# A change to a kernel

A Trainium2 kernel in raw Bass for eight cores. Each change is traced through the code before it is run; then its result is given, and at the end why.

## The inputs

From the reference program:

~~~python
D_MODEL = 2048
BATCH = 1
SEQ = 8192
DEPTH = 2
MEM_LEN = 256
HEAD_DIM = 128
N_MIX_HEADS = D_MODEL // HEAD_DIM
MEM_HEADS = 4
MEM_W = MEM_HEADS * HEAD_DIM
ATTN_GROUPS = ((128, 1), (512, 4), (2048, 16))
ATTN_HEADS = N_MIX_HEADS - MEM_HEADS
HEADS_PER_GROUP = ATTN_HEADS // len(ATTN_GROUPS)
ATTN_W = ATTN_HEADS * HEAD_DIM
ATTN_OUT_W = HEADS_PER_GROUP * HEAD_DIM
BLK = 128
SGU_GROUPS = ATTN_HEADS
SGU_GROUP_DIM = HEAD_DIM
SGU_W = SGU_GROUPS * SGU_GROUP_DIM
SGU_CHUNK = 128
ROT_DIM = HEAD_DIM // 4
ROPE_THETA = 500000.0
FFN_HIDDEN = ((8 * D_MODEL // 3 + 255) // 256) * 256
NORM_EPS = 1e-6
LN_EPS = 1e-5
NEG_INF = -1e30
kernel_name = 'hybrid_dilated_attn_gmlp_memory_trunk'
def setup_inputs(seed: int = 0) -> dict:
    key = jax.random.key(seed)
    ks = jax.random.split(key, 24)
    n_a = (DEPTH + 1) // 2
    n_b = DEPTH // 2
    def dense(k, shape, fan_in):
        return jax.random.normal(k, shape, jnp.float32) * (fan_in ** -0.5)
    def gain(k, shape):
        return 1.0 + 0.02 * jax.random.normal(k, shape, jnp.float32)
    def small(k, shape):
        return 0.02 * jax.random.normal(k, shape, jnp.float32)
    x = jax.random.normal(ks[0], (BATCH, SEQ, D_MODEL), jnp.float32)
    mem = jax.random.normal(ks[1], (BATCH, MEM_LEN, D_MODEL), jnp.float32)
    offset = jax.random.randint(ks[2], (BATCH, 1), 0, 4096, dtype=jnp.int32)
    positions = offset + jnp.arange(SEQ, dtype=jnp.int32)[None, :]
    return {
        'x': x,
        'mem': mem,
        'positions': positions,
        'mix_norm': gain(ks[3], (DEPTH, D_MODEL)),
        'mem_norm': gain(ks[4], (DEPTH, D_MODEL)),
        'w_mem_kv': dense(ks[5], (DEPTH, D_MODEL, 2 * MEM_W), D_MODEL),
        'ffn_norm': gain(ks[6], (DEPTH, D_MODEL)),
        'w_gate': dense(ks[7], (DEPTH, D_MODEL, FFN_HIDDEN), D_MODEL),
        'w_up': dense(ks[8], (DEPTH, D_MODEL, FFN_HIDDEN), D_MODEL),
        'w_down': dense(ks[9], (DEPTH, FFN_HIDDEN, D_MODEL), FFN_HIDDEN),
        'attn_w_in': dense(ks[10], (n_a, D_MODEL, 3 * ATTN_W + MEM_W), D_MODEL),
        'attn_w_out': dense(ks[11], (n_a, ATTN_OUT_W + MEM_W, D_MODEL), ATTN_OUT_W + MEM_W),
        'sgu_w_in': dense(ks[12], (n_b, D_MODEL, 2 * SGU_W + MEM_W), D_MODEL),
        'sgu_ln_g': gain(ks[13], (n_b, SGU_W)),
        'sgu_ln_b': small(ks[14], (n_b, SGU_W)),
        'sgu_w_spatial': dense(ks[15], (n_b, SGU_GROUPS, SGU_CHUNK, SGU_CHUNK), SGU_CHUNK),
        'sgu_b_spatial': gain(ks[16], (n_b, SGU_GROUPS, SGU_CHUNK)),
        'sgu_w_out': dense(ks[17], (n_b, SGU_W + MEM_W, D_MODEL), SGU_W + MEM_W),
        'final_norm': gain(ks[18], (D_MODEL,)),
    }
~~~

## The kernel

This version passes the check below. Parts that the changes do not touch are left out, as marked.

~~~python
import heapq
import numpy as np
import concourse.bass as bass
import concourse.mybir as mybir
from contextlib import ExitStack
from concourse.bass_utils import run_bass_kernel_spmd
F32 = mybir.dt.float32
BF16 = mybir.dt.bfloat16
F16 = mybir.dt.float16
I32 = mybir.dt.int32
AF = mybir.ActivationFunctionType
ALU = mybir.AluOpType
NCORES = 8
TOK = 1024
DM = 2048
FF = 5632
HALO = 2688
EPS = 1e-6
LN_EPS = 1e-5
KB = 1024
BASE = 16512
ENGS = ("pe", "act", "dve", "pool", "sp")
GR = 32
class Op:
    __slots__ = ("eng", "ins", "wr", "dur", "deps", "raw", "prio", "slot", "cnt", "pos", "start",
                 "end", "cons", "after", "follow", "nd", "lat", "tbl", "waits", "sig", "clk", "ready")
class Prog:
# ... lines 28 to 34 left out
        self.prio = 0.0
# ... lines 36 to 43 left out
    def op(self, eng, ins, rd=(), wr=(), dur=0.3, slot=None, lat=0.12, tbl=None, prio=None, after=()):
        o = Op()
        o.eng, o.dur, o.slot, o.lat, o.tbl = eng, dur, slot, lat, tbl
        o.ins = ins if isinstance(ins, list) else [ins]
        o.wr = wr
        self.prio += 1.0
        o.prio = self.prio if prio is None else prio
# ... lines 51 to 80 left out
        o.after = list(after)
# ... lines 82 to 201 left out
    def build(self):
# ... lines 203 to 212 left out
        with ExitStack() as es:
            sems = {e: es.enter_context(nc.semaphore("s_" + e)) for e in ENGS}
# ... lines 215 to 237 left out
def dvet(n, acc=1):
    return 0.16 + n / acc / 960.0
class Buf:
# ... lines 241 to 253 left out
    def r(self, lo=0, hi=None):
        hi = self.n if hi is None else hi
        return ("S", self.off + lo * self.es, self.off + hi * self.es)
    def r3(self, nb, stride, lo, hi):
        return [("S", self.off + (b * stride + lo) * self.es, self.off + (b * stride + hi) * self.es) for b in range(nb)]
# ... lines 259 to 265 left out
NFF = FF // 128
DGROUPS = [(0, 14), (14, 16), (30, 14)]
# ... lines 268 to 277 left out
def build():
    nc = bass.Bass("TRN2", target_bir_lowering=False)
    P = Prog(nc)
    def din(name, shape, dt=F32):
        return nc.dram_tensor(name, list(shape), dt, kind="ExternalInput").ap()
# ... lines 283 to 290 left out
    gfin_d = din("gfin", [128, DM])
# ... lines 292 to 294 left out
    w1 = din("w1", [14, 128, 4096])
    wo1 = din("wo1", [8, 128, 4096])
    wgu = din("wgu", [88, 128, 4096])
    wd = din("wd", [2, 128, NFF * DM])
    lngb_d = din("lngb", [128, 24])
    bsp_d = din("bsp", [128, 1536])
    wst_d = din("wst", [128, 1536])
    y = nc.dram_tensor("y", [TOK, DM], F32, kind="ExternalOutput").ap()
# ... lines 303 to 308 stand in the diff
    arenas = [(nc.alloc_sbuf_tensor_at(f"units{i}", [128, n], F16, offset=BASE + lo), lo)
              for i, (lo, n) in enumerate(((0, 24 * KB), (112 * KB, 46 * KB + 384)))]
    def unit_arena(off):
        return arenas[off >= 112 * KB]
    xs = sb("xs", 48 * KB, 64 * KB, F32)
    hT = sb("hT", 56 * KB, 32 * KB)
    hT16 = sb("hT16", 56 * KB, 32 * KB, F16)
    Vh = sb("Vh", 0, 4 * HALO * 2)
# ... lines 317 to 324 left out
    stg = [sb(f"stg{i}", o_ * KB, 16 * KB) for i, o_ in enumerate((160, 144, 88))]
# ... lines 326 to 330 left out
    tcm = sb("tcm", 100 * KB, 4 * KB, F32)
    attnT = sb("attnT", 156 * KB, 16 * KB)
    SA = [[sb(f"SA{i}_{c}", o_ * KB, 4 * KB, F16) for c, o_ in enumerate(oo)] for i, oo in enumerate(((0, 4), (32, 36), (96, 104)))]
    TA = {a_: sb(f"TA{a_}", a_ * KB, 8 * KB, F16) for a_ in (128, 136, 144)}
    snA = [sb(f"snA{i}", int(o_ * KB), 2 * KB, F32) for i, o_ in enumerate((201.5, 8, 40, 88, 90))]
    rot = [sb(f"rot{i}", (176 + 2 * i) * KB, 2 * KB, F32) for i in range(2)]
    rta = sb("rta", 180 * KB, 2 * KB, F32)
    rbf = [sb(f"rbf{i}", (42 + i) * KB, KB) for i in range(2)]
# ... lines 339 to 350 stand in the diff
    Btab = sb("Btab", 32 * KB, 6 * KB, F32)
    wsT = sb("wsT", 200 * KB, 3 * KB, F16)
    onesh = sb("onesh", 188 * KB, 256, F16)
    tV = [sb(f"tV{i}", o_ * KB, 4 * KB, F16) for i, o_ in enumerate((200, 184, 188))]
    tU = sb("tU", 40 * KB, 8 * KB, F16)
    snv = sb("snv", 152 * KB, 32 * KB, F32)
    snapU = [sb(f"snu{i}", (192 + 2 * i) * KB, 2 * KB, F32) for i in range(4)]
    ut = [sb(f"ut{i}", o_ * KB, KB, F16) for i, o_ in enumerate((203, 38, 39))]
    mkt = sb("mkt", 52 * KB, 2 * KB, F16)
    mvt = sb("mvt", 54 * KB, 2 * KB)
    memKTs = [sb("memKT0", 172 * KB, 2048), sb("memKT1", 184 * KB, 2048, F16)]
    memVs = [sb("memV0", 174 * KB, 2048), sb("memV1", 186 * KB, 2048)]
    pts = [[sb(f"pt{l}_{i}", o_ * KB + 1024 * i, 1024) for i in range(3 - l)] for l, o_ in enumerate((182, 188))]
# ... lines 364 to 384 left out
    psall = nc.alloc_psum_tensor("psall", [128, 8, 512], F32)
    def bank(b):
        return psall[:, b, :]
    def bankb(b):
        return psall[:, b, :].bitcast(F16)
    def PB(b):
        return ("P", b)
# ... lines 392 to 396 left out
    vbf_h = nc.alloc_sbuf_tensor_at("validbf", [128, 32], BF16, offset=BASE + small.off + 128)
# ... lines 398 to 401 left out
    def kreg(k):
        return ("K", k)
    stat_i = [0]
    def stat():
        i = stat_i[0] % 96
        stat_i[0] += 1
        return small[STAT0 + i:STAT0 + i + 1], ("K", "st%d" % i)
    def pe(ins, rd, wr, n, cnt=None, **kw):
        c = len(ins) if cnt is None else cnt
# ... lines 411 to 418 stand in the diff
        return P.op("pool", f, rd, wr, mb / 0.33, slot=slot, **kw)
    class Ring:
        order = (112, 120, 128, 136)
        n = 0
        bufs = {}
        gen = {}
        def load(self, src, half=False, at=None):
# ... lines 426 to 428 left out
            key = (at, half)
            if key not in self.bufs:
                self.bufs[key] = sb(f"ring{at}_{int(half)}", at * KB, 8 * KB, F16 if half else BF16)
# ... lines 432 to 441 left out
    def proj(b, n, mms, rd, split=2):
# ... lines 443 to 465 left out
    def rot_tables():
# ... lines 467 to 469 left out
        for which, dst in ((0, tabS), (1, tabC)):
            src = tang
            if which == 1:
                dve(lambda v: v.tensor_scalar(out=tcm.ap, in0=tang.ap, scalar1=float(np.pi / 2), scalar2=None, op0=ALU.add),
                    [tang.r()], [tcm.r()], 1024)
                src = tcm
# ... lines 476 to 493 left out
    def rot_group(rt, rb_, n, ca, sa, treg, outs, defer=0):
        ta, ro = rta.ap[:, 0:n], rt.ap[:, 0:n]
        pr = P.prio + defer if defer else None
        def dve(f, rd, wr, n, acc=1):
            return P.op("dve", f, rd, wr, dvet(n, acc), prio=pr)
# ... lines 499 to 502 left out
        for q, (dst, dreg, view) in enumerate(outs):
            src = view(rb_.ap[32 * q:32 * q + 32, 0:n])
# ... lines 505 to 509 left out
    def norm_T(src_of, n, g0, keep_rs=None, own=None, halo=None, stage=None):
        if stage is not None:
            sid, sg, step, base = stage[0], stage[1], n, 0
        elif own is None:
            sid = (0, 1, 2, 0, 1)[st_i[0]]
            st_i[0] += 1
            sg, step, base = stg[sid], n, 0
        else:
            sid, sg, step, base = 6 + own, hT, TOK, own * n
# ... lines 519 to 528 left out
        def front(after=(), pre=True):
# ... lines 530 to 606 left out
        if key not in held:
# ... lines 608 to 618 left out
        def vunit(tt, part=None):
# ... lines 620 to 662 left out
        st = {}
        q, cc = QUAD[bi]
        for nm, tab, rep in (("C", tabC, repC), ("S", tabS, repS)):
# ... lines 666 to 734 left out
        sr = [q[c].r() for q in SA]
        out, x, y_, op, rd, wr = {
            1: (s3[0], hq3(1, 0), hq3(1, 1), ALU.add, hreg(1, 0) + hreg(1, 1), [sr[0]]),
            2: (s3[1], s3[0], hq3(0, 0), ALU.subtract, [sr[0]] + hreg(0, 0), [sr[1]]),
            3: (hq3(1, 0), hq3(0, 0), hq3(1, 0), ALU.subtract, hreg(0, 0) + hreg(1, 0), hreg(1, 0)),
            4: (s3[2], hq3(0, 1), s3[1], ALU.subtract, hreg(0, 1) + [sr[1]], [sr[2]])}[which]
# ... lines 741 to 743 left out
    def piece0(src, kind, arg):
# ... lines 745 to 747 left out
        T = TA[144 if p == 1 else (128, 136)[p % 2]]
        X, Y = (0, 1) if p % 2 == 0 else (1, 0)
        st = {}
# ... lines 751 to 758 left out
        def prod(b, W, blk, mv, first, last):
            f, rg = mv
            for h in range(2):
                lo = blk * 1024 + h * 512
                pe([(lambda t, k=k: t.matmul(bank(b), W[blk * 1024 + k * 128:blk * 1024 + k * 128 + 128], f(k), start=(first and k == 0),
                                             stop=(last and k == 7), skip_group_check=True)) for k in range(h * 4, h * 4 + 4)],
                   [W.r(lo, lo + 512)] + rg, [PB(b)], 512)
# ... lines 766 to 811 left out
        def f1():
            prod(X, w, 0, hA(0, 0), True, False)
            st["s1"] = snapshot(X)
        def f2():
            prod(Y, w, 3, hA(1, 0), True, True)
            out(0, 0, bank(Y), PB(Y), st["s1"])
        def f3():
            prod(X, T, 2, sA(1), False, False)
            st["s2"] = snapshot(X)
        def f4():
            prod(Y, T, 1, hA(0, 1), True, False)
            st["s7"] = snapshot(Y)
        def f5():
            prod(X, T, 0, sA(0), False, False)
            out(1, 1, bank(X), PB(X), st["s7"])
        def f6():
            prod(Y, T, 3, hA(1, 1), False, True)
            out(0, 1, bank(Y), PB(Y), st["s2"])
        def f7():
            prod(X, w, 2, sA(2), False, True)
            out(1, 0, bank(X), PB(X), None)
            if kind == "qk":
                rt, rb_ = st["rt"]
                outs = [target(c, th, 32) for c in range(2) for th in range(2)]
                rot_group(rt, rb_, 512, tabC[0:512], tabS[0:512], [tabC.r(0, 512), tabS.r(0, 512)], outs, 24 if arg[1] < 2 else 0)
# ... lines 837 to 844 left out
        kind, th, n = XB[bi]
# ... lines 846 to 861 left out
    v_, k_ = halo_units(0, n0[2], n0[3])
    run(v_ + k_)
    n2, no0 = xnorm(2), xnorm(6)
    d2 = n2[0]()
    no0[0](after=d2[3:])
    v_, k_ = halo_units(1, n1[2], n1[3])
    interleave(v_ + k_, no0[1])
    n3, no1 = xnorm(3), xnorm(7)
    d3 = n3[0]()
    no1[0](after=d3[3:])
    v_, k_ = halo_units(2, n2[2], n2[3])
# ... lines 873 to 875 left out
    nm = norm_T(lambda qd: memT_d[:, qd * 1024:(qd + 1) * 1024], 256, 64, keep_rs=rsm, stage=(4, stgm))
    n5 = norm_T(x_src(5), 128, 0, halo=5, stage=(5, stg5))
    v_, k_ = halo_units(3, n3[2], n3[3])
# ... lines 879 to 886 left out
        sl = slice(k * 256, (k + 1) * 256)
# ... lines 888 to 890 left out
    PV, PK, PO = 0, 2 * HALO, 4 * HALO
    G3, G2 = 2048, 2560
    def park_halo(lo, hi):
        for buf, base, o_, nm_ in ((Vh, 0, PV, "v"), (KTh, 2 * HALO, PK, "k")):
# ... lines 895 to 903 left out
        for buf, base, o_, nm_ in ((Vh, VPOS[i] * HALO, PV, "v"), (KTh, i * HALO, PK, "k")):
            spdma(lambda q, buf=buf, base=base, o_=o_: q.dma_start(out=buf[base:base + HALO], in_=park[:, o_ + i * HALO:o_ + (i + 1) * HALO]),
                  [kreg("pk%s%d" % (nm_, lo)) for lo in (0, G3, G2)], [buf.r(base, base + HALO)], f"pl{nm_}{i}", 0.7)
        dst = Vo.ap.rearrange("p (g r) -> p g r", g=3)[:, :, VPOS[i] * 1024:VPOS[i] * 1024 + 1024]
        src = park[:, PO:PO + 6144].rearrange("p (g r) -> p g r", g=3)[:, :, i * 1024:i * 1024 + 1024]
# ... lines 909 to 918 left out
    v_, k_ = halo_units(4, n4[2], n4[3])
# ... lines 920 to 923 left out
    v_, k_ = halo_units(5, n5[2], n5[3])
# ... lines 925 to 930 left out
    for which in (1, 2, 4, 3):
# ... lines 932 to 942 left out
    def mem_attn(layer, m, q_ap, q_reg, dst, dst_regs, late=False):
# ... lines 944 to 972 left out
    def mem0(m, th, late=False):
# ... lines 974 to 1061 left out
        todo = [(0, [g1_item(-1), g1_item(0), g1_item(7)], (masks[0:512], 1, 512))]
# ... lines 1063 to 1078 left out
    def x_load(t, after=()):
# ... lines 1080 to 1136 left out
        lo = ((tok // 512 * 2 + k // 8) * 8 + k % 8) * 512 + tok % 512
        return slice(lo, lo + n)
    def hq_r(k, tok, n):
        sl = hq_(k, tok, n)
# ... lines 1141 to 1143 left out
    def norm_tile(xn, t, g0, early, lo, hi=2048):
# ... lines 1145 to 1160 left out
    def quads(c):
        cs = slice(c * 128, (c + 1) * 128)
        a11, a12, a21, a22 = (quarter(th, hf)[:, :, cs] for th in range(2) for hf in range(2))
        s1, s2, s4 = (S3[i][:, :, cs] for i in range(3))
        def hr(th, hf):
            return [hq_r(hf * 8 + k, th * 512 + cs.start, 128) for k in range(8)]
        def sr(i):
            return [Sq[i].r(k * 512 + cs.start, k * 512 + cs.stop) for k in range(8)]
        def tt(out, x, y_, op, rd, wr):
            dve(lambda v: v.tensor_tensor(out=out, in0=x, in1=y_, op=op), rd, wr, 1024, 2)
# ... lines 1171 to 1202 left out
    sg_i = [0]
    sn_i = [0]
    def hq(hf, th):
        return (lambda k: hTq[hq_(hf * 8 + k, th * 512, 512)],
                [hq_r(hf * 8 + k, th * 512, 512) for k in range(8)])
    def sq_(i):
        return (lambda k: Sq[i][k * 512:(k + 1) * 512], [Sq[i].r()])
    def ffn(layer, tiles_done, half_done):
        bufs = {}
        nl = [0]
        live = {}
        todo_ = []
        done_ = set()
        def pump():
            prog = True
            while prog:
                prog = False
                held_ = []
                for e in list(todo_):
                    key, lo, hi, req, fn = e
                    if all(r in done_ for r in req) and not any(a < hi and lo < b for a, b in live.values()) \
                            and not any(a < hi and lo < b for a, b in held_):
                        todo_.remove(e)
                        live[key] = (lo, hi)
                        done_.add(key)
                        fn()
                        prog = True
                    else:
                        held_.append((lo, hi))
        def want(key, buf, lo, hi, req, fn):
            r = buf.r(lo, hi)
            todo_.append((key, r[1], r[2], req, fn))
        def retire(*keys):
            for k in keys:
# ... lines 1237 to 1243 stand in the diff
                pooldma(lambda g_, rb=rb, src=wgu[layer * NFF + nl[0]]: g_.dma_start(out=rb.ap, in_=src), [], [rb.r()], f"f{rslot(nl[0])}", 2.1)
                nl[0] += 1
        def tsum(p):
            w, T = bufs[p], fT[p % 2]
            dve(lambda v: v.tensor_tensor(out=T[0:2048], in0=w[1024:3072], in1=w[0:2048], op=ALU.subtract),
                [w.r(0, 3072)], [T.r(0, 2048)], 2048, 2)
            dve(lambda v: v.tensor_tensor(out=T[2048:3072], in0=w[2048:3072], in1=T[0:1024], op=ALU.subtract),
                [w.r(2048, 3072), T.r(0, 1024)], [T.r(2048, 3072)], 1024, 2)
            dve(lambda v: v.tensor_tensor(out=T[3072:4096], in0=w[3072:4096], in1=T[2048:3072], op=ALU.subtract),
                [w.r(3072, 4096), T.r(2048, 3072)], [T.r(3072, 4096)], 1024, 2)
        def take(pool, ctr):
            ctr[0] += 1
            return pool[ctr[0] % len(pool)]
        up_i = [0]
        def steps(p):
            w, T = bufs[p], fT[p % 2]
            X, Y, V = {0: (0, 1, 6), 1: (3, 4, 7), 2: (2, 5, 1)}.get(p, ((0, 1, 2), (3, 4, 5))[p % 2])
            sb_ = fst[p % 4]
            def prod(b, W, blk, mv, first, last):
                f, rg = mv
                pe([(lambda t, k=k: t.matmul(bank(b), W[blk * 1024 + k * 128:blk * 1024 + k * 128 + 128], f(k),
                                             start=(first and k == 0), stop=(last and k == 7), skip_group_check=True)) for k in range(8)],
                   [W.r(blk * 1024, blk * 1024 + 1024)] + rg, [PB(b)], 512)
            def snapshot(b):
                s_ = take(snap, sn_i)
                act(lambda a: a.copy(out=s_.ap, in_=bank(b)), [PB(b)], [s_.r()], 512)
                return s_
            def hidden(th, g_src, g_reg, u):
                sg = take(sgb, sg_i)
                act(lambda a: a.activation(out=sg.ap, in_=g_src, func=AF.Silu), [g_reg], [sg.r()], 512, tbl="silu")
                so, sr = sb_[th * 512:th * 512 + 512], sb_.r(th * 512, th * 512 + 512)
                dve(lambda v: v.tensor_tensor(out=so, in0=u.ap, in1=sg.ap, op=ALU.mult), [u.r(), sg.r()], [sr], 512, 2)
            st = {}
            def f1():
                prod(X, w, 0, hq(0, 0), True, False)
                st["s1"] = snapshot(X)
            def f2():
                prod(Y, w, 3, hq(1, 0), True, True)
                u = st["u0"] = take(upb, up_i)
                s1 = st["s1"]
                dve(lambda v: v.tensor_tensor(out=u.ap, in0=bank(Y), in1=s1.ap, op=ALU.add), [PB(Y), s1.r()], [u.r()], 512)
# ... lines 1285 to 1291 left out
            def f3():
                prod(X, T, 2, sq_(1), False, False)
                st["s2"] = snapshot(X)
            def f4():
                prod(V, T, 1, hq(0, 1), True, False)
                st["s7"] = snapshot(V)
            def f5():
                prod(X, T, 0, sq_(0), False, False)
                g1 = snapshot(X)
                s7 = st["s7"]
                dve(lambda v: v.tensor_tensor(out=g1.ap, in0=g1.ap, in1=s7.ap, op=ALU.add), [g1.r(), s7.r()], [g1.r()], 512)
                st["g1"] = g1
            def f6():
                prod(V, T, 3, hq(1, 1), False, True)
                u = take(upb, up_i)
                s2, g1 = st["s2"], st["g1"]
                dve(lambda v: v.tensor_tensor(out=u.ap, in0=bank(V), in1=s2.ap, op=ALU.add), [PB(V), s2.r()], [u.r()], 512)
                hidden(1, g1.ap, g1.r(), u)
            def f7():
                prod(X, w, 2, sq_(2), False, True)
                hidden(0, bank(X), PB(X), st["u0"])
# ... lines 1313 to 1318 stand in the diff
        BS = {(n, k): sb(f"b{layer}_{n}_{k}", o_ * KB, DGROUPS[steps_[n][0]][1] * 512, F16) for n in range(6) for k, o_ in zip(BKEYS, BPLACE[layer][n])}
        def uq(u, G, kh, h):
            return [u.r(k * 256 + h * 128, k * 256 + h * 128 + 128) for k in range(kh * G // 2, (kh + 1) * G // 2)]
        def unit_want(g, tp):
            f0, G = DGROUPS[g]
            u, v_ = U[g, tp]
            n = G * 64
            a = u.ap.rearrange("p (e k h q) -> p e k h q", e=2, h=2, q=128)
            a11, a12, a21, a22 = a[:, 0, :, 0, :], a[:, 1, :, 0, :], a[:, 0, :, 1, :], a[:, 1, :, 1, :]
            s_ = [v_[i * n:(i + 1) * n].rearrange("p (k q) -> p k q", q=128) for i in range(3)]
            sr = [v_.r(i * n, (i + 1) * n) for i in range(3)]
# ... lines 1330 to 1347 stand in the diff
            G = DGROUPS[steps_[n][0]][1]
            w_ = G * 256
            base = DGROUPS[steps_[n][0]][0] * DM + steps_[n][1] * G * 1024
            def load(key):
# ... lines 1352 to 1359 stand in the diff
                for i in range(4):
                    sl = slice(i * c, (i + 1) * c)
                    dve(lambda v, sl=sl: v.tensor_tensor(out=o_[sl], in0=x[sl], in1=y_[sl], op=ALU.subtract),
                        [x.r(sl.start, sl.stop), y_.r(sl.start, sl.stop)], [o_.r(sl.start, sl.stop)], c, 2, prio=P.prio + 8 + 3 * i)
            def t2():
                sum_("B22", "T1", "T2")
                sum_("B22", "B12", "B12")
                done_.add((n, "T3"))
            for k in ("B11", "B12", "B22", "B21"):
                load(k)
            want((n, "T1"), BS[n, "T1"], 0, w_, [(n, "B11"), (n, "B12")], lambda: sum_("B12", "B11", "T1"))
            want((n, "T2"), BS[n, "T2"], 0, w_, [(n, "B22"), (n, "T1")], t2)
            want((n, "T4"), BS[n, "T4"], 0, w_, [(n, "B21"), (n, "T2")], lambda: sum_("B21", "T2", "T4"))
        set_i = [0]
        def dsets(n, tps):
            g, jp = steps_[n]
            G = DGROUPS[g][1]
# ... lines 1377 to 1381 left out
            def A(kh, h):
                return (lambda u, k: u[0][(kh * hG + k) * 256 + h * 128:(kh * hG + k) * 256 + h * 128 + 128], lambda u: uq(u[0], G, kh, h), "U")
            def S(i):
                o_ = i * hG * 128
                return (lambda u, k: u[1][o_ + k * 128:o_ + k * 128 + 128], lambda u: [u[1].r(o_, o_ + hG * 128)], f"U{i + 1}")
            def prod(b, a_, u, key, first, last):
                f, rg, _ = a_
                w = BS[n, key]
                pe([(lambda t, k=k: t.matmul(bank(b), f(u, k), w[k * 512:(k + 1) * 512], start=(first and k == 0), stop=(last and k == hG - 1),
                                             skip_group_check=True)) for k in range(hG)], [w.r()] + rg(u), [PB(b)], 512)
            j1, j2 = 2 * jp, 2 * jp + 1
            for i, (b, a_, key, first, last, dt, j) in enumerate((
# ... lines 1394 to 1397 left out
                for tp in tps:
                    if key == "B12":
                        assert (n, "T3") in done_
                    assert (n, key) in live and (a_[2], g, tp) in live, (n, tp, key, a_[2])
                    prod(banks[tp][b], a_, U[g, tp], key, first, last)
                    add_x(banks[tp][b], 2 * tp + dt, j)
                    if tp == 3:
                        retire((n, key))
                    if jp == 1 and i in (2, 4, 5, 6):
                        retire((("U2", "U1", "U", "U3")[(2, 4, 5, 6).index(i)], g, tp))
        def fits(*bufs_):
            for b in bufs_:
                r = b.r()
# ... lines 1411 to 1420 stand in the diff
                todo = [first[q][i] for q in range(3) for i in range(2)]
                todo += [lambda q=q, c=c: first[q][7](c) for c in range(4) for q in range(2)] + first[0][3:7]
# ... lines 1423 to 1428 stand in the diff
                        live["q", th, hf] = hTq.r((th * 2 + hf) * 4096, (th * 2 + hf + 1) * 4096)[1:]
                for i in range(3):
                    hold(("S", i), Sq[i])
                for i in range(4):
                    hold(("fr", i), fring[i])
                    hold(("fs", i), fst[i])
                for i in range(2):
                    hold(("ft", i), fT[i])
                for k, bl in (("sn", snap), ("up", upb), ("sg", sgb)):
                    for i, b in enumerate(bl):
                        hold((k, i), b)
                for k in range(14):
                    done_.add(("hid", DGROUPS[0][1] - 1))
                step_want(0)
                for tp in range(4):
                    unit_want(0, tp)
            if p == NFF - 2:
                break
# ... lines 1447 to 1453 stand in the diff
        for i, f in enumerate(zip(steps(NFF - 2)[0:7], steps(NFF - 1)[0:7])):
# ... lines 1455 to 1460 stand in the diff
        retire(*[("sn", i) for i in range(6)], *[("up", i) for i in range(4)], *[("sg", i) for i in range(3)])
        for g in range(3):
            done_.add(("hid", sum(DGROUPS[g]) - 1))
        pump()
        for n, (g, jp) in enumerate(steps_):
            if n + 1 < len(steps_):
                step_want(n + 1)
                if jp == 1:
                    for tp in range(4):
                        unit_want(g + 1, tp)
# ... lines 1471 to 1488 left out
        if tp in (1, 2):
# ... lines 1490 to 1505 left out
        for o_, x, y_ in (("T1", "B12", "B11"), ("T2", "B22", "T1"), ("B12", "B22", "B12"), ("T4", "B21", "T2")):
# ... lines 1507 to 1511 left out
        t0, st = ts[0], ts[1] - ts[0]
        ap = G1.ap.rearrange("p (t r) -> p t r", r=2048)[:, t0:t0 + st + 1:st, lo:lo + n]
        return ap, [G1.r(t * 2048 + lo, t * 2048 + lo + n) for t in ts]
    def v_unit(cb, B, pair):
        X, Y = vset[0] % 4, 4 + vset[0] % 2
        V = Y
        vset[0] += 1
        st = {}
        def A(hf, th):
            return (lambda k, t: hTq[hq_(hf * 8 + k, th * 512 + t * 128, 128)],
                    [hq_r(hf * 8 + k, th * 512 + t * 128, 128) for k in range(8) for t in pair])
        def S(i):
            return (lambda k, t: Sq[i][k * 512 + t * 128:k * 512 + t * 128 + 128], [Sq[i].r(k * 512 + t * 128, k * 512 + t * 128 + 128) for k in range(8) for t in pair])
        def prod(b, a_, key, first, last):
            f, rg = a_
            w, _, wr = B[key]
            for i, t in enumerate(pair):
                pe([(lambda e, k=k, i=i, t=t: e.matmul(bank(b)[:, i * 256:(i + 1) * 256], f(k, t), w(k), start=(first and i == 0 and k == 0),
                                             stop=(last and i == 1 and k == 7), skip_group_check=True)) for k in range(8)],
                   wr + rg, [PB(b)], 256)
        def snapshot(b):
# ... lines 1533 to 1535 left out
            rg = [snv.r(t * 1024 + 768, (t + 1) * 1024) for t in (2 * i, 2 * i + 1)]
# ... lines 1537 to 1540 left out
        def fin(dt, c):
            return g_tiles([t + 4 * dt for t in pair], cb * 512 + c * 256, 256)
# ... lines 1543 to 1549 left out
        def add(dst, a_, a_r, s_):
            dve(lambda v: v.tensor_tensor(out=dst[0], in0=a_, in1=s_[0], op=ALU.add), a_r + s_[1], dst[1], 512)
            gelu(dst, dst[0], dst[1])
        def f1():
            prod(X, A(0, 0), "B11", True, False)
            st["s1"] = snapshot(X)
        def f2():
            prod(Y, A(1, 0), "B21", True, True)
            add(fin(0, 0), two(bank(Y)), [PB(Y)], st["s1"])
        def f3():
            prod(X, S(1), "T2", False, False)
            st["s2"] = snapshot(X)
        def f4():
            prod(V, A(0, 1), "B12", True, False)
            st["s7"] = snapshot(V)
        def f5():
            prod(X, S(0), "T1", False, False)
            g1 = snapshot(X)
            add(fin(1, 1), g1[0], g1[1], st["s7"])
        def f6():
            prod(V, A(1, 1), "T4", False, True)
            add(fin(1, 0), two(bank(V)), [PB(V)], st["s2"])
            stats(1)
        def f7():
            prod(X, S(2), "B22", False, True)
            d = fin(0, 1)
            gelu(d, two(bank(X)), [PB(X)])
            stats(0)
# ... lines 1578 to 1583 left out
        B = blocks_v(cb)
# ... lines 1585 to 1621 left out
        ur, hr, rr = kreg("lnu"), kreg("lnh"), kreg("lnr")
# ... lines 1623 to 1643 left out
        T = tU
# ... lines 1645 to 1649 left out
    def piece_u(w, rows, gated):
        T = tU
        o_ = pb_i[0] % 4
        X, Y, V = ((0, 1, 2), (3, 0, 1), (2, 3, 0), (1, 2, 3))[o_]
        pb_i[0] += 1
        st = {}
        def A(hf, th):
            return (lambda k: hTq[hq_(hf * 8 + k, th * 512, 512)], [hq_r(hf * 8 + k, th * 512, 512) for k in range(8)])
        def S(i):
            return (lambda k: Sq[i][k * 512:(k + 1) * 512], [Sq[i].r()])
        def prod(b, W, blk, mv, first, last):
            f, rg = mv
            for h in range(2):
                lo = blk * 1024 + h * 512
                pe([(lambda t, k=k: t.matmul(bank(b), W[blk * 1024 + k * 128:blk * 1024 + k * 128 + 128], f(k), start=(first and k == 0),
                                             stop=(last and k == 7), skip_group_check=True)) for k in range(h * 4, h * 4 + 4)],
                   [W.r(lo, lo + 512)] + rg, [PB(b)], 512)
# ... lines 1667 to 1671 left out
        def out(c, th, src, src_r, s_=None):
# ... lines 1673 to 1695 left out
        g1 = snapshot(X)
# ... lines 1697 to 1703 left out
        dst, dr = g_row(g, th)
# ... lines 1705 to 1710 left out
        for th in range(2):
# ... lines 1712 to 1747 left out
        for hf in range(2):
# ... lines 1749 to 1755 left out
    last = [(t, 2) for t in (0, 4, 1, 5)] + [(0, 3), (4, 3), (2, 2), (1, 3), (3, 2), (5, 3), (6, 2), (7, 2)] + [(t, 3) for t in (2, 3, 6, 7)]
# ... lines 1757 to 1805 left out
    g1 = T0 - 128 + np.arange(128)
# ... lines 1807 to 1830 left out
    rg = lambda a, n: np.arange(a, a + n)
# ... lines 1832 to 1834 left out
    half = 16
# ... lines 1836 to 1853 left out
    pw = []
# ... lines 1855 to 1859 left out
        g_, u_ = np.asarray(inp["w_gate"][l], np.float32), np.asarray(inp["w_up"][l], np.float32)
# ... lines 1861 to 1865 left out
        for f0, G in DGROUPS:
# ... lines 1867 to 1901 left out
        T0 = c * TOK
# ... lines 1903 to 1915 left out
        pr = np.zeros((4, 1024), np.int32)
# ... lines 1917 to 1928 left out
~~~

## The check

Each version is built for the chip and then run in the instruction-level simulator with its race detector on. The run must end, and the outputs must be finite and agree with the reference within bounds. A version can fail by a data race, a semaphore race, a deadlock, NaN or inf, wrong values, a read of memory that it has not written, or a refusal by the build. The simulator fills memory that was never written with NaN and refuses most reads of bytes that still belong to an earlier tile.

## Change 1, to the kernel above

~~~diff
--- before.py
+++ after.py
@@ -303,6 +303,7 @@
     mk1d = nc.dram_tensor("mk1d", [128, 1024], F16).ap()
     mv1d = nc.dram_tensor("mv1d", [128, 1024], BF16).ap()
     hid = nc.dram_tensor("hid", [4, 128, NFF * 256], F16).ap()
+    xpk = nc.dram_tensor("xpk", [128, 4 * DM], F32).ap()
     park = nc.dram_tensor("park", [128, 4 * HALO + 6144], BF16).ap()
     def sb(name, off, nbytes, dt=BF16, arena=None):
         return Buf(nc, name, off, nbytes, dt, arena=arena)
@@ -339,12 +340,20 @@
     cjunk = sb("cjunk", 203 * KB + 512, 512, F32)
     hTq = sb("hTq", 0, 32 * KB, F16)
     Sq = [sb(f"Sq{i}", (128 + 8 * i) * KB, 8 * KB, F16) for i in range(3)]
-    fring = [sb(f"fr{i}", o_ * KB, 8 * KB, F16) for i, o_ in enumerate((112, 184, 120, 192))]
+    fring = [sb(f"fr{i}", o_ * KB, 8 * KB, F16, unit_arena(o_ * KB)) for i, o_ in enumerate((112, 184, 120, 192))]
     fT = [sb(f"ft{i}", o_ * KB, 8 * KB, F16) for i, o_ in enumerate((152, 160))]
     fst = [sb(f"fs{i}", 40 * KB + 2048 * i, 2048, F16) for i in range(4)]
-    snap = [sb(f"snap{i}", 168 * KB + 2048 * i, 2048, F32) for i in range(6)]
-    upb = [sb(f"upb{i}", 180 * KB + 1024 * i, 1024, F16) for i in range(4)]
+    snap_h = nc.alloc_sbuf_tensor_at("snaps", [128, 3 * KB], F32, offset=BASE + 168 * KB)
+    snap = [sb(f"snap{i}", 168 * KB + 2048 * i, 2048, F32, (snap_h, 168 * KB)) for i in range(6)]
+    upb = [sb(f"upb{i}", 180 * KB + 1024 * i, 1024, F16, unit_arena(180 * KB)) for i in range(4)]
     sgb = [sb(f"sgb{i}", 200 * KB + 1024 * i, 1024, F16) for i in range(3)]
+    frp = [sb(f"frp{i}", o_ * KB, 16 * KB, F16, unit_arena(o_ * KB)) for i, o_ in enumerate((112, 184))]
+    T0p = [sb(f"t0p{i}", (152 + 4 * i) * KB, 4 * KB, F16) for i in range(2)]
+    T2p, T3p = sb("t2p", 160 * KB, 4 * KB, F16), sb("t3p", 164 * KB, 4 * KB, F16)
+    s1p, u0p = sb("s1p", 168 * KB, 4 * KB, F32, (snap_h, 168 * KB)), sb("u0p", 180 * KB, 2 * KB, F16, unit_arena(180 * KB))
+    SL = {k: sb("sl" + k, o_ * KB, 8 * KB, F16) for k, o_ in (("a", 80), ("b", 88), ("d", 96))}
+    TL = {k: sb("tl" + k, o_ * KB, 4 * KB, F16) for k, o_ in (("a", 104), ("b", 108), ("d", 32))}
+    snq = {k: sb("snq" + k, o_ * KB, KB, F32) for k, o_ in (("a", 36), ("b", 37), ("d", 38))}
     gfin = sb("gfin", 134 * KB, 8 * KB, F32)
     G1 = sb("G1", 152 * KB, 32 * KB, F16)
     memT1p = sb("memT1p", 164 * KB, 8 * KB)
@@ -411,8 +420,10 @@
         return P.op("pe", ins, rd, wr, c * mmt(n), **kw)
     def act(f, rd, wr, n, tbl=None, **kw):
         return P.op("act", f, rd, wr, actt(n), tbl=tbl, **kw)
+    last_dve = [None]
     def dve(f, rd, wr, n, acc=1, **kw):
-        return P.op("dve", f, rd, wr, dvet(n, acc), **kw)
+        last_dve[0] = P.op("dve", f, rd, wr, dvet(n, acc), **kw)
+        return last_dve[0]
     def spdma(f, rd, wr, slot, mb, **kw):
         return P.op("sp", f, rd, wr, mb / 0.33, slot=slot, **kw)
     def pooldma(f, rd, wr, slot, mb, **kw):
@@ -1237,7 +1248,7 @@
                 del live[k]
             pump()
         def rslot(p):
-            return p % 4 if p < NFF - 3 else (2, 3, 0)[p - NFF + 3]
+            return (0, 2, 1, 3)[p % 4] if p < NFF - 3 else (2, 3, 0)[p - NFF + 3]
         def load_upto(done):
             while nl[0] < NFF and max([q for q in range(nl[0]) if rslot(q) == rslot(nl[0])], default=-1) <= done:
                 rb = bufs[nl[0]] = fring[rslot(nl[0])]
@@ -1313,6 +1324,173 @@
                 spdma(lambda q: q.dma_start(out=hid[:, :, p * 256:(p + 1) * 256].rearrange("t p c -> p t c"),
                                             in_=sb_.ap.rearrange("p (t c) -> p t c", t=4)), [sb_.r()], [kreg(f"hid{p}")], f"h{p % 4}", 0.3)
             return [f1, f2, f3, f4, f5, f6, f7, f3c]
+        HB = {"a": 0, "b": 4096, "d": 8192}
+        WB_ = {"a": 0, "b": 3, "d": 1}
+        def level2_forms(key):
+            blk = hTq[HB[key]:HB[key] + 4096].rearrange("p (k t) -> p k t", t=512)
+            sl = SL[key]
+            s_ = [sl[i * 1024:(i + 1) * 1024].rearrange("p (k t) -> p k t", t=256) for i in range(4)]
+            a11, a12, a21, a22 = (blk[:, kp * 4:kp * 4 + 4, tt_ * 256:tt_ * 256 + 256] for tt_ in range(2) for kp in range(2))
+            def hr(tt_, kp):
+                lo = HB[key] + tt_ * 256
+                return [hTq.r(lo + k * 512, lo + k * 512 + 256) for k in range(kp * 4, kp * 4 + 4)]
+            def sr(i):
+                return [sl.r(i * 1024, (i + 1) * 1024)]
+            for out, x, y_, op, rd, i in ((s_[0], a21, a22, ALU.add, hr(1, 0) + hr(1, 1), 0), (s_[1], s_[0], a11, ALU.subtract, sr(0) + hr(0, 0), 1),
+                                          (s_[3], a11, a21, ALU.subtract, hr(0, 0) + hr(1, 0), 3), (s_[2], a12, s_[1], ALU.subtract, hr(0, 1) + sr(1), 2)):
+                dve(lambda v, out=out, x=x, y_=y_, op=op: v.tensor_tensor(out=out, in0=x, in1=y_, op=op), rd, sr(i), 1024, 2, prio=P.prio + 20)
+        def pw(n):
+            return frp[n % 2]
+        def wblk(n, c, b, lo=0, hi=1024):
+            o_ = c * 4096 + b * 1024
+            return pw(n)[o_ + lo:o_ + hi], pw(n).r(o_ + lo, o_ + hi)
+        def pair_load(n, half):
+            src = wgu[layer * NFF + 2 * n:layer * NFF + 2 * n + 2, :, half * 2048:half * 2048 + 2048].rearrange("c p x -> p c x")
+            dst = pw(n).ap.rearrange("p (c x) -> p c x", c=2)[:, :, half * 2048:half * 2048 + 2048]
+            pooldma(lambda g_: g_.dma_start(out=dst, in_=src), [], pw(n).r3(2, 4096, half * 2048, half * 2048 + 2048), f"fp{half}{n % 2}", 2.1)
+            if half:
+                nl[0] = 2 * n + 2
+                for p in (2 * n, 2 * n + 1):
+                    bufs[p] = fring[rslot(p)]
+        def pair_sum(n, which):
+            v4 = pw(n).ap.rearrange("p (c b x) -> p c b x", c=2, b=4)
+            two_ = lambda b_: b_.ap.rearrange("p (c x) -> p c x", c=2)
+            wr = lambda b: [wblk(n, c, b)[1] for c in range(2)]
+            T0 = T0p[n % 2]
+            out, x, y_, rd, w_ = {0: (two_(T0), v4[:, :, 1], v4[:, :, 0], wr(1) + wr(0), [T0.r()]),
+                                  1: (v4[:, :, 1], v4[:, :, 2], v4[:, :, 1], wr(1) + wr(2), wr(1)),
+                                  2: (two_(T2p), v4[:, :, 2], two_(T0), wr(2) + [T0.r()], [T2p.r()]),
+                                  3: (two_(T3p), v4[:, :, 3], two_(T2p), wr(3) + [T2p.r()], [T3p.r()])}[which]
+            dve(lambda v: v.tensor_tensor(out=out, in0=x, in1=y_, op=ALU.subtract), rd, w_, 2048, 2, prio=P.prio + 14)
+        def level2_sums(n, key):
+            b, T = WB_[key], TL[key]
+            w = pw(n).ap
+            o0, o1 = b * 1024, 4096 + b * 1024
+            x01 = w[:, o1:o1 + 1024].rearrange("p (c x) -> p c x", c=2)
+            y01 = w.rearrange("p (c x) -> p c x", c=2)[:, :, o0:o0 + 512]
+            R_ = lambda c, lo: wblk(n, c, b, lo, lo + 512)[1]
+            pr = P.prio + 14
+            dve(lambda v: v.tensor_tensor(out=T[0:1024].rearrange("p (c x) -> p c x", c=2), in0=x01, in1=y01, op=ALU.subtract),
+                [R_(1, 0), R_(1, 512), R_(0, 0)], [T.r(0, 1024)], 1024, 2, prio=pr)
+            dve(lambda v: v.tensor_tensor(out=T[1024:1536], in0=w[:, o1 + 512:o1 + 1024], in1=T[0:512], op=ALU.subtract),
+                [R_(1, 512), T.r(0, 512)], [T.r(1024, 1536)], 512, 2, prio=pr)
+            dve(lambda v: v.tensor_tensor(out=T[1536:2048], in0=w[:, o0 + 512:o0 + 1024], in1=T[1024:1536], op=ALU.subtract),
+                [R_(0, 512), T.r(1024, 1536)], [T.r(1536, 2048)], 512, 2, prio=pr)
+        def level2(n, key, A, B, fin):
+            b, T, sl, q4 = WB_[key], TL[key], SL[key], snq[key]
+            def h(kp, tt_):
+                lo = HB[key] + kp * 2048 + tt_ * 256
+                return lambda k: hTq[lo + k * 512:lo + k * 512 + 256], [hTq.r(lo + k * 512, lo + k * 512 + 256) for k in range(4)]
+            def S(i):
+                return lambda k: sl[i * 1024 + k * 256:i * 1024 + k * 256 + 256], [sl.r(i * 1024, (i + 1) * 1024)]
+            def W(c, half):
+                ap, rg = wblk(n, c, b, half * 512, half * 512 + 512)
+                return lambda k: ap[:, k * 128:k * 128 + 128], rg
+            def Tt(i):
+                return lambda k: T[i * 512 + k * 128:i * 512 + k * 128 + 128], T.r(i * 512, (i + 1) * 512)
+            def mul(bk, half, w_, h_, start=False):
+                (wf, wr), (hf, hr) = w_, h_
+                pe([(lambda t, k=k: t.matmul(bank(bk)[:, half * 256:half * 256 + 256], wf(k), hf(k), start=(start and k == 0), stop=False,
+                                             skip_group_check=True)) for k in range(4)], [wr] + hr, [PB(bk)], 256)
+            def f1():
+                mul(B, 0, W(0, 0), h(0, 0), True)
+            def f4():
+                mul(B, 1, Tt(1), S(3))
+                act(lambda a: a.copy(out=bank(A)[:, 0:256], in_=bank(B)[:, 0:256]), [PB(B)], [PB(A)], 256)
+                act(lambda a: a.copy(out=q4.ap, in_=bank(B)[:, 256:512]), [PB(B)], [q4.r()], 256)
+            def f2():
+                mul(A, 0, W(0, 1), h(1, 0))
+            def f3():
+                mul(B, 0, Tt(2), S(1))
+                act(lambda a: a.copy(out=bank(A)[:, 256:512], in_=bank(B)[:, 0:256]), [PB(B)], [PB(A)], 256)
+                dve(lambda v: v.tensor_tensor(out=bank(A)[:, 256:512], in0=bank(A)[:, 256:512], in1=q4.ap, op=ALU.add), [PB(A), q4.r()], [PB(A)], 256)
+            def f5():
+                mul(B, 0, Tt(0), S(0))
+                dve(lambda v: v.tensor_tensor(out=bank(B)[:, 256:512], in0=bank(B)[:, 0:256], in1=q4.ap, op=ALU.add), [PB(B), q4.r()], [PB(B)], 256)
+            def f6():
+                mul(A, 1, Tt(3), h(1, 1))
+                fin(0)
+            def f7():
+                mul(B, 0, W(1, 1), S(2))
+                fin(1)
+            return [f1, f2, f3, f4, f5, f6, f7]
+        YB, VB = (2, 3), (4, 5)
+        l2 = {}
+        def pair_steps(n):
+            X = ((0, 1), (6, 7))[n % 2]
+            st = {}
+            def snap_to(b, i):
+                act(lambda a: a.copy(out=snap[i].ap, in_=bank(b)), [PB(b)], [snap[i].r()], 512)
+            def u0(c):
+                if c:
+                    dve(lambda v: v.tensor_tensor(out=u0p.ap.rearrange("p (c t) -> p c t", c=2), in0=psall[:, YB[0]:YB[1] + 1, :],
+                                                  in1=s1p.ap.rearrange("p (c t) -> p c t", c=2), op=ALU.add), [PB(YB[0]), PB(YB[1]), s1p.r()], [u0p.r()], 1024)
+            def prod(b, W, lo, mv):
+                f, rg = mv
+                pe([(lambda t, k=k: t.matmul(bank(b), W[lo + k * 128:lo + k * 128 + 128], f(k), start=False, stop=False, skip_group_check=True)) for k in range(8)],
+                   [W.r(lo, lo + 1024)] + rg, [PB(b)], 512)
+            def gated(c, th, g_src, g_reg, u):
+                sg = take(sgb, sg_i)
+                act(lambda a: a.activation(out=sg.ap, in_=g_src, func=AF.Silu), [g_reg], [sg.r()], 512, tbl="silu")
+                st_ = fst[(2 * n + c) % 4]
+                def fin():
+                    dve(lambda v: v.tensor_tensor(out=st_[th * 512:th * 512 + 512], in0=u.ap, in1=sg.ap, op=ALU.mult), [u.r(), sg.r()],
+                        [st_.r(th * 512, th * 512 + 512)], 512, 2)
+                return fin
+            def f3(c):
+                prod(X[c], T2p, c * 1024, sq_(1))
+                snap_to(X[c], 2 + c)
+            def f5(c):
+                prod(X[c], T0p[n % 2], c * 1024, sq_(0))
+            def g1(c):
+                s7 = snap[4 + c]
+                dve(lambda v: v.tensor_tensor(out=s7.ap, in0=bank(X[c]), in1=s7.ap, op=ALU.add), [PB(X[c]), s7.r()], [s7.r()], 512)
+                st[c] = gated(c, 1, s7.ap, s7.r(), upb[2 + c])
+            def f6(c):
+                prod(VB[c], T3p, c * 1024, hq(1, 1))
+                dve(lambda v: v.tensor_tensor(out=upb[2 + c].ap, in0=bank(VB[c]), in1=snap[2 + c].ap, op=ALU.add), [PB(VB[c]), snap[2 + c].r()], [upb[2 + c].r()], 512)
+                st[c]()
+            def f7(c):
+                p = 2 * n + c
+                prod(X[c], pw(n), c * 4096 + 2048, sq_(2))
+                gated(c, 0, bank(X[c]), PB(X[c]), upb[c])()
+                spdma(lambda q: q.dma_start(out=hid[:, :, p * 256:(p + 1) * 256].rearrange("t p c -> p t c"),
+                                            in_=fst[p % 4].ap.rearrange("p (t c) -> p t c", t=4)), [fst[p % 4].r()], [kreg(f"hid{p}")], f"h{p % 4}", 0.3)
+            l2[n] = {"a": level2(n, "a", X[0], X[1], lambda c: snap_to(X[c], c)), "b": level2(n, "b", YB[0], YB[1], u0),
+                     "d": level2(n, "d", VB[0], VB[1], lambda c: snap_to(VB[c], 4 + c))}
+            return [lambda f=f, c=c: f(c) for f in (f3, f5, f6, f7) for c in range(2)] + [g1]
+        def subs(n, names):
+            for nm in names.split():
+                l2[n][nm[0]][int(nm[1]) - 1]()
+        def pair(n, last):
+            plain = plains.pop(n)
+            if not last:
+                pair_sum(n + 1, 0)
+                level2_sums(n + 1, "a")
+                plains[n + 1] = pair_steps(n + 1)
+            for i, f in enumerate(plain[0:8]):
+                f()
+                subs(n, ("d2 d3 b1 b4", "d5 b2 b3", "d6 b5", "d7 b6", "b7", "", "", "")[i])
+                if i in (2, 3):
+                    plain[8](i - 2)
+                if i == 3:
+                    pair_load(n + 2, 0)
+                if last:
+                    if i == 5:
+                        tsum(2 * n + 2)
+                    continue
+                subs(n + 1, ("", "", "", "a1 a4", "a2 a3", "a5", "a6", "a7 d1 d4")[i])
+                if i == 1:
+                    pair_sum(n + 1, 1)
+                    pair_sum(n + 1, 2)
+                if i == 3:
+                    level2_sums(n + 1, "d")
+                    level2_sums(n + 1, "b")
+                if i == 5:
+                    pair_sum(n + 1, 3)
+            pair_load(n + 2, 1)
+        plains = {}
+        L2A, L2B = 4, 36
         U = {(g, tp): (sb(f"u{layer}_{g}_{tp}", int(UPLACE[layer][g][tp][0] * KB), DGROUPS[g][1] * 512, F16, unit_arena(UPLACE[layer][g][tp][0] * KB)),
                        sb(f"v{layer}_{g}_{tp}", int(UPLACE[layer][g][tp][1] * KB), DGROUPS[g][1] * 384, F16, unit_arena(UPLACE[layer][g][tp][1] * KB))) for g in range(3) for tp in range(4)}
         steps_ = [(g, jp) for g in range(3) for jp in range(2)]
@@ -1330,18 +1508,18 @@
             r = {(kh, h): uq(u, G, kh, h) for kh in range(2) for h in range(2)}
             def load():
                 spdma(lambda q: q.dma_start(out=u.ap, in_=hid[tp][:, f0 * 256:(f0 + G) * 256]),
-                      [kreg(f"hid{f0 + k}") for k in range(G)], [u.r()], f"u{tp}", G * 0.066, lat=4.0)
-            def tt(out, x, y_, op, rd, wr):
-                dve(lambda v: v.tensor_tensor(out=out, in0=x, in1=y_, op=op), rd, wr, n, 2)
+                      [kreg(f"hid{f0 + k}") for k in range(G)], [u.r(), kreg(f"uin{tp}")], f"u{tp}", G * 0.066, lat=4.0)
+            def tt(out, x, y_, op, rd, wr, **kw):
+                dve(lambda v: v.tensor_tensor(out=out, in0=x, in1=y_, op=op), rd, wr, n, 2, **kw)
             def s1():
-                tt(s_[0], a21, a22, ALU.add, r[0, 1] + r[1, 1], [sr[0]])
+                tt(s_[0], a21, a22, ALU.add, r[0, 1] + r[1, 1], [sr[0]], after=[last_dve[0]] if g == 0 else [])
             def s23():
                 tt(s_[1], s_[0], a11, ALU.subtract, [sr[0]] + r[0, 0], [sr[1]])
                 tt(a21, a11, a21, ALU.subtract, r[0, 0] + r[0, 1], r[0, 1])
             def s4():
                 tt(s_[2], a12, s_[1], ALU.subtract, r[1, 0] + [sr[1]], [sr[2]])
             want(("U", g, tp), u, 0, G * 256, [("hid", f0 + G - 1)], load)
-            want(("U1", g, tp), v_, 0, n, [("U", g, tp)], s1)
+            want(("U1", g, tp), v_, 0, n, [("U", g, tp)] + ([("tail", 5)] if g == 0 else []), s1)
             want(("U2", g, tp), v_, n, 2 * n, [("U1", g, tp)], s23)
             want(("U3", g, tp), v_, 2 * n, 3 * n, [("U2", g, tp)], s4)
         def step_want(n):
@@ -1352,8 +1530,8 @@
                 o_ = base + ("B11", "B21", "B12", "B22").index(key) * w_
                 b_ = BS[n, key]
                 want((n, key), b_, 0, w_, [], lambda: pooldma(lambda q: q.dma_start(out=b_.ap, in_=wd[layer][:, o_:o_ + w_]),
-                                                              [U[0, 3][0].r()] if n == 1 else [], [b_.r()],
-                                                              f"b{key}", G * 0.131))
+                                                              [kreg("uin3")] if n == 1 else [], [b_.r()],
+                                                              f"b{key}", G * 0.147))
             def sum_(x, y_, o_):
                 x, y_, o_ = (BS[n, k] for k in (x, y_, o_))
                 c = G * 64
@@ -1411,10 +1589,21 @@
                 assert not any(a < r[2] and r[1] < e for a, e in live.values())
         def hold(key, buf):
             live[key] = buf.r()[1:]
+        for t in range(4, 8):
+            spdma(lambda q, t=t: q.dma_start(out=xpk[:, (t - 4) * DM:(t - 3) * DM], in_=xs[t * DM:(t + 1) * DM]), [xs.r(t * DM, (t + 1) * DM)],
+                  [kreg("xpk%d" % t)], f"xp{t}", 1.05)
         load_upto(-1)
         tsum(0)
         for p in range(NFF):
-            if p + 1 < NFF and p != 1:
+            if L2A <= p < L2B:
+                if p % 2 == 0:
+                    pair(p // 2, p == L2B - 2)
+                continue
+            if p == L2B:
+                for t in range(4, 8):
+                    spdma(lambda q, t=t: q.dma_start(out=xs[t * DM:(t + 1) * DM], in_=xpk[:, (t - 4) * DM:(t - 3) * DM]), [kreg("xpk%d" % t)],
+                          [xs.r(t * DM, (t + 1) * DM)], f"xs{t}", 1.05)
+            if p + 1 < NFF and p != 1 and p + 1 != L2A:
                 tsum(p + 1)
             if p == 0:
                 first = {q: steps(q) for q in range(3)}
@@ -1423,6 +1612,20 @@
                 todo.append(lambda: tsum(2))
             else:
                 todo = first[p][3 if p == 1 else 2:7] if p < 3 else steps(p)[0:7]
+            if p == 2:
+                for key in "abd":
+                    level2_forms(key)
+            if p == L2A - 1:
+                n = L2A // 2
+                plains[n] = pair_steps(n)
+                pair_sum(n, 0)
+                level2_sums(n, "a")
+                pair_sum(n, 1)
+                level2_sums(n, "d")
+                level2_sums(n, "b")
+                pro = ["", "", "a1 a4", "a2 a3", "a5", "a6", "a7 d1 d4"]
+                todo = [lambda f=f, i=i: (f(), subs(n, pro[i]), pair_sum(n, 2) if i == 4 else None, pair_sum(n, 3) if i == 5 else None)
+                        for i, f in enumerate(todo)]
             if p == NFF - 8:
                 for th in range(2):
                     for hf in range(2):
@@ -1447,7 +1650,7 @@
             for f in todo:
                 f()
             load_upto(p)
-            if p == NFF - 7 or p == NFF - 3:
+            if p == NFF - 6 or p == NFF - 3:
                 retire(("fr", rslot(p)))
             if p >= NFF - 4:
                 retire(("fs", p % 4))
@@ -1455,6 +1658,7 @@
             f[0]()
             f[1]()
             retire((("q", 0, 0), ("q", 0, 1), ("S", 1), ("q", 1, 0), ("S", 0), ("q", 1, 1), ("S", 2))[i])
+            done_.add(("tail", i))
             if i == 5:
                 retire(("ft", 0), ("ft", 1))
         retire(("fr", rslot(NFF - 2)), ("fr", rslot(NFF - 1)), ("fs", (NFF - 2) % 4), ("fs", (NFF - 1) % 4))
~~~

### Trace

1. Hunks in diff order.
- DRAM `xpk` [128, 4*DM] F32 is added.
- `fring` and `upb` move into the unit arenas, and `snap` into `snap_h` (12 KiB at 168). New views are `frp` 112/184, `T0p` 152/156, `T2p` 160, `T3p` 164, `s1p` 168, `u0p` 180, `SL` 80/88/96, `TL` 104/108/32 and `snq` 36/37/38.
- `last_dve` remembers the latest vector op.
- `rslot` becomes (0,2,1,3)[p%4].
- `level2_*`, `pair_*`, `subs` and `pair` add a second Strassen-Winograd level for p = 4..35, on banks (0,1)/(6,7), (2,3), (4,5).
- `unit_want` gains key `uin{tp}`, a `("tail",5)` requirement and an `after`. The B loads of step 1 read `uin3`.
- `xs` tiles 4..7 are saved at entry and restored at p=36. Prologue at p=2 and p=3. The retire moves to NFF-6.

2. Are tiles 4..7 preserved? `xs` starts at 48 KB with 8 KB per tile, so they occupy 80..112, exactly `SL` plus `TL` a and b. The save reads `xs.r(...)` and writes `kreg("xpk%d")`. `level2_forms` at p=2 writes `SL` regions overlapping those reads, so the tracker sees the WAR. The restore at p==36 reads the same keys and follows all level-2 uses. The p=0 list is fully printed and contains no producer of `xs`. The second layer's save reuses the keys. The order holds.

3. Ring slots. p=4→0 (112), 5→2 (120), 6→1 (184), 7→3 (192). So `frp[0]` is pair 2 and `frp[1]` is pair 3. `load_upto(0..3)` brings 4..7, nl=8. Pair 2 loads 8, 9 (nl=10). Pair 17 loads 38, 39 into `frp[1]`, nl=40, and rslot(38)=1, rslot(39)=3 agree. At p=36 `load_upto(36)` gives 40 → slot 0. Then 41→2 after 37, 42→3 after 39, 43→0 after 40. The last user of slot 1 is 38=NFF-6, matching the moved retire. `fring` and `frp` share one arena handle, so the bytes are read under the name that wrote them.

4. Is a half overwritten early? `pair_load(n+2, 0)` comes at i==3, after `subs(n, "d7 b6")`. Blocks 0 and 1 serve a and d, whose last uses are a7 (previous pair) and d7. Half 1 comes after f7 (block 2) and b7 (block 3). It closes.

5. Algebra. T0=W(1,0)-W(0,0). The second row of `y01` is at 4096+o0, giving T1=W(1,1)-W(1,0). T2=W(1,1)-T0, T3=W(0,1)-T2. The forms are S0=a21+a22, S1=S0-a11, S3=a11-a21, S2=a12-S1.
B0=P1, B1=P7. A0=P1+P2. B0+=T2·S1 gives U2. A1=U2+P7, then +T3·a22. B0+=T0·S0, B1=B0+q4, then B0+=W(1,1)·S2. These are the four Winograd outputs. Block choices a:0, b:3, d:1 with bases 0, 4096, 8192 match `hq(0,0)`, `hq(1,0)`, `hq(0,1)`. Quarter 8192 holds the in-place difference, already used by p=0's f4.

6. Written bits. Only `f1` starts, on bank B. `f4` finds bits clear in columns 256:512 and overwrites. Bank A has no start: ACT writes it and `mul(A, ...)` must add. The Trainium skill's PSUM page says engine writes do not alter the bits, and that a matmul without `first_mm` adds where the bit is set. So does every A bank carry set bits on all 512 columns? Bank 0: p=0 X. Bank 2: p=2 X. Bank 4: p=3 Y. Bank 6: p=0 V. Each was started at full width, and later starts hit only banks 1, 3, 5, 7. Bits are set on A for every trip. On B they are set by f1 and f4 before `prod` adds.

7. Bank reuse. In p=3 (banks 3,4,5), a1/a4 at i=2 use banks 1 and 0, both finished. d1/d4 at i=6 use 5 and 4, after f6's read of 5 and f2's read of 4. In a middle trip d1/d4 of n+1 come at i=7, after `f6(1)` at i=5. `u0` reads banks 2 and 3 at i=4, before the next b1. `PB` keys cover whole banks, so engine collisions are ordered.

8. Temporaries across trips.
- `T2p`: read at i=0,1, rewritten after f at i=1.
- `T3p`: read at i=4,5, rewritten after f at i=5.
- `T0p` alternates.
- `TL` d and b are rewritten at i=3 after d7 and b6. `TL` a is rewritten at pair start, after a6.
- In the prologue `T2p` covers blocks 0,1 of `fT[1]`. It is written at i=4 after f5 read block 0 and f4 read block 1. `T3p` covers blocks 2,3 and is written after f6.
- The last trip's `tsum(36)` at i=5 covers `T0p[1]`, last read at i=3.

9. Fixed `snap` against the rotating counter: could a6 at p=3, writing `snap[0]`, destroy a live value? With four snapshots a step (f3c's body is left out) p=3 begins at count 12: s1=1, s2=2, s7=3, g1=4. a6 writes 0 and a7 writes 1 after f2 consumed s1. Layer 0 makes 48 in all, a multiple of six, so layer 1 repeats this. In pairs `s1p` (0,1) is read at i=4 and rewritten at i=6,7. Snaps 2,3 are written at i=0,1 and read at i=4,5. Snaps 4,5 are filled by d6 and d7 at i=2,3, just before `plain[8](i - 2)`. No live value is lost.

10. Gate path. At most two `sgb` entries wait (g1 for c=0 and 1) before f6 drains them, out of three. `u0p` equals `upb[0..1]`, same arena, consumed by f7. The hid DMA keys are unchanged.

11. Operand legality. Each vector op has at most one PSUM input; `u0` has one spanning two banks. PSUM writes are fp32. The casting weight load is on the gpsimd queue; `xpk` moves F32 to F32 on sp. Partition steps stay in dim 0.

12. Down-phase wants. U1 waits for `("tail",5)`, always added before the `retire` of ft that pumps. `after` names an op already created, so no cycle. `uin3` replaces the read of `U[0, 3]` with an order key; the B loads read `wd`, not those bytes. At p==36 the holds are taken when plain steps resume.

13. Left out: `Buf`'s arena offset arithmetic for an F32 arena, the semaphore total after new slots, BPLACE, and any long-lived data in 32..39 KB. No verdict is drawn from them.

14. No printed line gives a fault. The riskiest access is the unstarted accumulation onto ACT-written bank A, closed by the full-width starts of p=0..3 and by starts confined to B. Added fp16 rounding from the second level is the residual concern. The forecast is a pass.

Verdict before the run: it passes the check (chance of passing: 82 in 100).

### Result

The version passed the check. It also gave the right result on a Trainium2 chip.

## Why change 1 passed

A near version read memory that it had not written, or went out of bounds:

~~~text
RuntimeError: Attempt to read data for sbuf tensor frp0_117 (id: 80) accessed memory that's potentially conflicting with
  - fr0_94 (line 246, 
~~~

From that version to this one (the hunks that bear on the fault; 3 others are left out):

~~~diff
--- before.py
+++ after.py
@@ -341,14 +341,15 @@
     hTq = sb("hTq", 0, 32 * KB, F16)
     Sq = [sb(f"Sq{i}", (128 + 8 * i) * KB, 8 * KB, F16) for i in range(3)]
-    fring = [sb(f"fr{i}", o_ * KB, 8 * KB, F16) for i, o_ in enumerate((112, 184, 120, 192))]
+    fring = [sb(f"fr{i}", o_ * KB, 8 * KB, F16, unit_arena(o_ * KB)) for i, o_ in enumerate((112, 184, 120, 192))]
     fT = [sb(f"ft{i}", o_ * KB, 8 * KB, F16) for i, o_ in enumerate((152, 160))]
     fst = [sb(f"fs{i}", 40 * KB + 2048 * i, 2048, F16) for i in range(4)]
-    snap = [sb(f"snap{i}", 168 * KB + 2048 * i, 2048, F32) for i in range(6)]
-    upb = [sb(f"upb{i}", 180 * KB + 1024 * i, 1024, F16) for i in range(4)]
+    snap_h = nc.alloc_sbuf_tensor_at("snaps", [128, 3 * KB], F32, offset=BASE + 168 * KB)
+    snap = [sb(f"snap{i}", 168 * KB + 2048 * i, 2048, F32, (snap_h, 168 * KB)) for i in range(6)]
+    upb = [sb(f"upb{i}", 180 * KB + 1024 * i, 1024, F16, unit_arena(180 * KB)) for i in range(4)]
     sgb = [sb(f"sgb{i}", 200 * KB + 1024 * i, 1024, F16) for i in range(3)]
-    frp = [sb(f"frp{i}", o_ * KB, 16 * KB, F16) for i, o_ in enumerate((112, 184))]
+    frp = [sb(f"frp{i}", o_ * KB, 16 * KB, F16, unit_arena(o_ * KB)) for i, o_ in enumerate((112, 184))]
     T0p = [sb(f"t0p{i}", (152 + 4 * i) * KB, 4 * KB, F16) for i in range(2)]
     T2p, T3p = sb("t2p", 160 * KB, 4 * KB, F16), sb("t3p", 164 * KB, 4 * KB, F16)
-    s1p, u0p = sb("s1p", 168 * KB, 4 * KB, F32), sb("u0p", 180 * KB, 2 * KB, F16)
+    s1p, u0p = sb("s1p", 168 * KB, 4 * KB, F32, (snap_h, 168 * KB)), sb("u0p", 180 * KB, 2 * KB, F16, unit_arena(180 * KB))
     SL = {k: sb("sl" + k, o_ * KB, 8 * KB, F16) for k, o_ in (("a", 80), ("b", 88), ("d", 96))}
     TL = {k: sb("tl" + k, o_ * KB, 4 * KB, F16) for k, o_ in (("a", 104), ("b", 108), ("d", 32))}
~~~

The easiest place to break was pair 2. Chunks 4 and 5 are loaded by `load_upto` through `fring[0]` and `fring[2]` (112 and 120 KB). They are then read through `frp[0]`, a 16 KB view at 112 KB, in `pair_sum`, `level2_sums`, `wblk` and `f7`. Pair 3 does the same with `fring[1]`, `fring[3]` and `frp[1]`. At the other end, chunks 36 to 39 are loaded through `frp` and read through `fring`.

The bytes are right because `rslot` now gives (0, 2, 1, 3). They are legal to read because both lists pass `unit_arena(o_ * KB)`, so one SBUF tensor owns writer and reader.

The near version built both lists without that argument. Its message says a read of `frp0_117` met bytes conflicting with `fr0_94`: the pair view and the ring slot as two tensors. The first such read is likely `pair_sum(n, 0)` at p=3. The rule, that written bytes belong to the tensor that wrote them, comes from the stated check and the message. `snap_h` for `snap` and `s1p`, and the unit arena for `upb` and `u0p`, remove the same mismatch at 168 and 180 KB; no printed run shows those failing.

The trace in hindsight. The forecast was right. Step 3 decided it: `fring` and `frp` "share one arena handle", with the slot walk recounted as 4→0, 5→2, 6→1, 7→3 and 40→0. Step 10 closed `u0p`/`upb`; the matching `snap_h` link between `snap` and `s1p` was not stated. Step 14 ranked accumulation onto ACT-written bank A as riskiest. That argument holds, but the near failure was the naming one.

Recounts agree: 12 plain steps of four snapshots give 48, and bank 6 is started by p=0's V. Steps 2 and 9 lean on the body of `f3c`, left out. The pass settles the arena arithmetic, semaphore total and fp16 rounding doubts for the tested inputs, and the chip result was right too.

To carry over. When a change reads several ring slots through one wider view, check both that the slot order makes the bytes adjacent and that the loading view and the reading view are built on the same SBUF tensor, at the entry to and the exit from the new path.
